# A change to a kernel

A Trainium2 kernel in raw Bass. Each change is traced through the code before it is run; then its result is given, and at the end why.

## The inputs

From the reference program:

~~~python
D_MODEL = 1024
BATCH = 1
SEQ = 512
DEPTH = 2
N_A_LAYERS = DEPTH // 2
N_B_LAYERS = DEPTH - N_A_LAYERS
HEAD_DIM = 64
SB_HEADS = D_MODEL // HEAD_DIM
NSA_HEADS = D_MODEL // HEAD_DIM
NSA_KV_GROUPS = 4
NSA_HPG = NSA_HEADS // NSA_KV_GROUPS
CMP_LEN = 32
CMP_STRIDE = 16
CMP_HIDDEN = 256
SEL_LEN = 64
SEL_TOPK = 16
WINDOW = 512
D_FF = 4 * D_MODEL
ROPE_THETA = 500000.0
ROT_DIM = HEAD_DIM // 4
Q_BLOCK = 128
NORM_EPS = 1e-5
NEG = -1e30
FORCED_SCORE = 1e6
DEPTH_2 = 1
MIX_WIDTH = D_MODEL
SWA_Q_HEADS = 8
SWA_KV_HEADS = 2
SWA_GROUP = SWA_Q_HEADS // SWA_KV_HEADS
WINDOW_2 = 128
BLOCK = 128
DIFF_HEADS = 4
DIFF_VDIM = 2 * HEAD_DIM
SWA_Q_COLS = SWA_Q_HEADS * HEAD_DIM
SWA_KV_COLS = SWA_KV_HEADS * HEAD_DIM
DIFF_QK_COLS = DIFF_HEADS * 2 * HEAD_DIM
DIFF_V_COLS = DIFF_HEADS * DIFF_VDIM
IN_COLS = SWA_Q_COLS + 2 * SWA_KV_COLS + 2 * DIFF_QK_COLS + DIFF_V_COLS
SWA_OUT = SWA_Q_HEADS * HEAD_DIM
DIFF_OUT = DIFF_HEADS * DIFF_VDIM
MEM_LEN = 256
CROSS_HEADS = 4
def setup_inputs(seed=0):
    out = dict(first_inputs(seed))
    for name, value in second_inputs(seed + 1).items():
        if name != "x":
            out[name + "_2"] = value
    return out
def setup_inputs(seed=0):
    import zlib
    import numpy as np
    out = dict(_drawn_inputs(seed))
    spreads = {}
    factors = {'kv_norm': 8.0,
     'nsa_gate_b': 4.53,
     'g_mix_2': 4.641,
     'sinks_2': 8.0,
     'lambda_q1_2': 6.379,
     'lambda_k1_2': 4.569,
     'lambda_k2_2': 4.039,
     'g_diff_2': 5.433,
     'g_cross_2': 8.0,
     'g_mem_2': 8.0,
     'g_mlp_2': 10.011,
     'g_final_2': 8.33}
    for name, (base, spread) in spreads.items():
        noise = np.random.default_rng([zlib.crc32(name.encode()), seed]).standard_normal(out[name].shape)
        drawn = base * np.exp(spread * noise) if base else spread * noise
        out[name] = __import__('jax').numpy.asarray(drawn.astype(out[name].dtype))
    for name, factor in factors.items():
        out[name] = (out[name] * factor).astype(out[name].dtype)
    return out
~~~

## The kernel

This version passes the check below. Parts that the changes do not touch are left out, as marked.

~~~python
import concourse.bass as bass
from concourse import mybir
from concourse.alu_op_type import AluOpType as ALU
from contextlib import ExitStack
import numpy as np
F32 = mybir.dt.float32
F32R = mybir.dt.float32r
I32 = mybir.dt.int32
ACT = mybir.ActivationFunctionType
AXL = mybir.AxisListType
P = 128
S = 512
D = 1024
KT = D // P
QT = S // P
MEM = 256
HD = 64
BLK = 256
# ... lines 19 to 34 left out
NBLK = 0
# ... lines 36 to 41 left out
GATE = KEYS + 8
QUERIES = (KEYS + 9, KEYS + 11, KEYS + 13, KEYS + 14)
GAINED = [KEYS, KEYS + 1, KEYS + 2, KEYS + 3, VALUES[0], VALUES[1], GATE, *QUERIES]
GAINS = ["mix0", "mlp0", "kv", "mix1", "mlp1", "final1", "mix2", "mem", "cross", "mlp2", "final2"]
LATE_PARTS = (((4, 6), (5, 6), (6, 6), (0, 7)), ((1, 7), (2, 7), (3, 7), (4, 7)), ((5, 7), (6, 7), (7, 6), (7, 7)))
def build_program(nc, dram, out):
    b = FIRST
    with ExitStack() as ctx:
# ... lines 50 to 57 left out
        def sem(name):
            return ctx.enter_context(nc.semaphore(name))
# ... lines 60 to 65 left out
        w_hi = place("w_hi", [P, 2, KT, BLK], F32R)
        w_lo = place("w_lo", [P, 2, KT, BLK], F32R)
        OOFF = base[0]
        o_hi = place("o_hi", [P, KT, S], F32R)
        o_lo = place("o_lo", [P, KT, S], F32R)
# ... lines 71 to 74 left out
        rstd = place("rstd", [P, S])
# ... lines 76 to 87 left out
        ones = place("ones", [P, P])
# ... lines 89 to 102 left out
        eps_c = place("eps_c", [P, 2])
# ... lines 104 to 165 left out
        c_v = place("c_v", [P, 2, D], at=AOFF + 24 * KB)
# ... lines 167 to 176 left out
        ps = ctx.enter_context(nc.psum_tensor("ps", [P, 8, S], F32))
        flat = ps[:, :, :].rearrange("p a b -> p (a b)")
        raw_landed = [sem("raw_landed0"), sem("raw_landed1")]
        hi_ready, split_ready = sem("hi_ready"), sem("split_ready")
        tile_done, tile_free = sem("tile_done"), sem("tile_free")
        x_landed = [sem("x_landed%d" % i) for i in range(4)]
        w_landed = [sem("w_landed%d" % i) for i in range(3)]
        wf_hi, wf_lo, sums_landed = sem("wf_hi"), sem("wf_lo"), sem("sums_landed")
        first_landed, const_landed, mem_landed, pos_landed = sem("first_landed"), sem("const_landed"), sem("mem_landed"), sem("pos_landed")
        out_stored, shifted, dup_k, dup_a = sem("out_stored"), sem("shifted"), sem("dup_k"), sem("dup_a")
        sq_ready, acc_ready, sum_done = sem("sq_ready"), sem("acc_ready"), sem("sum_done")
        std_ready, rstd_ready = sem("std_ready"), sem("rstd_ready")
        mem_hi, mem_split, mem_squared, mem_added, final1_ready = (sem(n) for n in (
            "mem_hi", "mem_split", "mem_squared", "mem_added", "final1_ready"))
        rstd_copied, xg_ready, xp_ready = (sem(n) for n in ("rstd_copied", "xg_ready", "xp_ready"))
        hhi_ready, h_ready, xn_ready = sem("hhi_ready"), sem("h_ready"), sem("xn_ready")
        hid_y, hid_hi, hid_ready, hid_scaled = sem("hid_y"), sem("hid_hi"), sem("hid_ready"), sem("hid_scaled")
        tok_made, tok_gained, tok_high, tok_ready = sem("tok_made"), sem("tok_gained"), sem("tok_high"), sem("tok_ready")
        sums_made, sums_high, plain_high, plain_ready = sem("sums_made"), sem("sums_high"), sem("plain_high"), sem("plain_ready")
# ... lines 196 to 201 stand in the diff
        c_s, c_mx, c_nm, c_p, c_rc, c_pn, c_t, c_c0, c_c1, c_pv, c_ohi, c_olo = (sem("x_" + n) for n in (
            "s", "mx", "nm", "p", "rc", "pn", "t", "c0", "c1", "pv", "ohi", "olo"))
        n_s, n_mx, n_nm, n_p, n_rc, n_pn, n_pv, n_ohi, n_olo = (sem("n_" + n) for n in (
            "s", "mx", "nm", "p", "rc", "pn", "pv", "ohi", "olo"))
        n_t, n_c0, n_c1 = sem("n_t"), sem("n_c0"), sem("n_c1")
        k_upper, n_upper = sem("k_upper"), sem("n_upper")
        b_added, b_hi, b_split, half_ready, cgel, cexp, ccmp, ccmp_done = (sem("c_" + n) for n in (
            "add", "bhi", "bsplit", "half", "gel", "exp", "cmp", "done"))
        cturned = sem("c_turned")
        part_high, part_ready, gates_turned = sem("part_high"), sem("part_ready"), sem("gates_turned")
        t_swapped, t_sines, t_cosines, t_turned = sem("t_swapped"), sem("t_sines"), sem("t_cosines"), sem("t_turned")
        gsum, g_ready, lam_s, lam_e, consts_ready = sem("gsum"), sem("g_ready"), sem("lam_s"), sem("lam_e"), sem("consts_ready")
        trig_v, trig_a = sem("trig_v"), sem("trig_a")
        r_swapped, r_sines, r_cosines, r_turned = sem("r_swapped"), sem("r_sines"), sem("r_cosines"), sem("r_turned")
        f_s, f_mx, f_snk, f_p, f_rc, f_scaled, f_a, f_t, f_c0, f_pv, f_hi, f_lo = (sem("f_" + n) for n in (
            "s", "mx", "snk", "p", "rc", "scaled", "a", "t", "c0", "pv", "hi", "lo"))
        va_turned, va_ready = sem("va_turned"), sem("va_ready")
        d_scaled_late = sem("d_scaled_late")
        d_od, d_squared, d_summed, d_log, d_rstd, d_scaled, d_turned, d_hi, d_lo = (sem("d_" + n) for n in (
            "od", "squared", "summed", "log", "rstd", "scaled", "turned", "hi", "lo"))
        def wait(eng, s, value):
            if not isinstance(value, int) or value > 0:
                eng.wait_ge(s, value)
        def f32(ap):
            return ap.bitcast(F32)
        def span(start, n):
            return bass.ds(start, n) if not isinstance(start, int) else slice(start, start + n)
        def norm(first, splits, squares, parts):
            return dict(first=first, splits=splits, squares=squares, parts=parts)
        sq, acc, acc2 = nrm[:, 0, :], nrm[:, 1, :], rstd[:, :]
        g_of = lambda name: gain[:, GAINS.index(name), :]
        x_split = lambda g: (x, S, g, h_hi, h_lo)
        NORMS = dict(
# ... lines 235 to 241 left out
            mlp2=norm(b["co"], [x_split(g_of("mlp2"))], [(x, S, None, acc)], "T"),
            final2=norm(NBLK - 4, [], [(x, S, None, acc)], "columns"))
# ... lines 244 to 258 left out
        def scalar_tile(act, name, t, squares=True, splits=True, final=None):
# ... lines 260 to 265 left out
                act.wait_ge(tile_free, 4 + 2 * k["first"] + t + 1)
            for src, n, g, hi, lo in k["splits"] if splits else []:
                act.activation(hi[:, t, 0:n], src[:, t, :], ACT.Copy, scale=1.0 if g is None else g[:, t:t + 1]).then_inc(hhi_ready, 1)
            m = len(k["squares"])
            for p, (src, n, g, into) in enumerate(k["squares"] if squares else []):
                if t > 0:
                    wait(act, acc_ready, square_free(k, name, t, p))
                act.activation((into if t == 0 else square_of(name, t, p))[:, 0:n], src[:, t, :], ACT.Square,
                               scale=1.0 if g is None else g[:, t:t + 1]).then_inc(sq_ready, 1)
        def vector_tile(dve, name, t, squares=True, splits=True):
            k = NORMS[name]
            m = len(k["splits"])
            for p, (src, n, g, hi, lo) in enumerate(k["splits"] if splits else []):
                dve.wait_ge(hhi_ready, k["h0"] + m * t + p + 1)
                if g is None:
                    dve.tensor_tensor(lo[:, t, 0:n], src[:, t, :], f32(hi[:, t, 0:n]), ALU.subtract).then_inc(h_ready, 1)
                    continue
                dve.scalar_tensor_tensor(out=lo[:, t, 0:n], in0=src[:, t, :], scalar=g[:, t:t + 1], in1=f32(hi[:, t, 0:n]),
                                         op0=ALU.mult, op1=ALU.subtract).then_inc(h_ready, 1)
            m = len(k["squares"])
            for p, (src, n, g, into) in enumerate(k["squares"] if squares else []):
                dve.wait_ge(sq_ready, k["s0"] + m * t + p + 1)
                if t > 0 and not (k["parts"] == "columns" and t == KT - 1):
                    wait(dve, acc_ready, k["a0"] + m * (t - 1) + p)
                    dve.tensor_tensor(into[:, 0:n], into[:, 0:n], square_of(name, t, p)[:, 0:n], ALU.add).then_inc(acc_ready, 1)
            if squares and k["parts"] == "double" and t == KT - 1:
                dve.wait_ge(acc_ready, k["a1"] - 1)
                dve.scalar_tensor_tensor(out=acc2, in0=acc, scalar=EPS, in1=acc2, op0=ALU.mult, op1=ALU.add).then_inc(acc_ready, 1)
        def scalar_memory(act, first, n):
            for t in range(first, first + n):
                act.wait_ge(mem_landed, 16)
                act.activation(m_hi[:, t, :], mem[:, t, :], ACT.Copy, scale=g_of("mem")[:, t:t + 1]).then_inc(mem_hi, 1)
                wait(act, mem_added, t - 1)
                act.activation((macc if t == 0 else msq)[:, :], mem[:, t, :], ACT.Square).then_inc(mem_squared, 1)
        def vector_memory(dve, first, n):
            for t in range(first, first + n):
# ... lines 302 to 305 left out
                if t > 0:
                    wait(dve, mem_added, t - 1)
                    dve.tensor_tensor(macc[:, :], macc[:, :], msq[:, :], ALU.add).then_inc(mem_added, 1)
        MEMORY_TILES = {0: (0, 2), 1: (2, 3), 2: (5, 3)}
        def tensor_root(pe, name):
            k = NORMS[name]
            wait(pe, std_ready, k["i"])
# ... lines 313 to 317 left out
            else:
                pe.wait_ge(acc_ready, k["a1"])
# ... lines 320 to 329 left out
            mm.then_inc(sum_done, 1)
        def scalar_root(act, name):
            k = NORMS[name]
            if name == "mix0":
                for t in (KT - 2, KT - 1):
                    scalar_tile(act, name, t, splits=False)
                act.wait_ge(sums_landed, 16 * len(FIRST_CONSTS))
            act.wait_ge(sum_done, k["i"] + 1)
            root = lambda dst, src, e=0: act.activation(dst, src, ACT.Sqrt, bias=eps_c[:, e:e + 1], scale=1.0 / D)
            if k["parts"] == "double":
                root(sq, ps[:, 4, :])
                root(rcol[:, :], ps[:, 6, 0:QT], 1)
                root(rstd[:, :], ps[:, 5, :], 1).then_inc(std_ready, 1)
                return
            if k["parts"] == "memory":
                root(mrstd[:, :], ps[:, 5, 0:MEM])
                root(rcol[:, 0:2], ps[:, 6, 0:2]).then_inc(std_ready, 1)
# ... lines 347 to 349 left out
            root(rstd[:, :], ps[:, 4, :]).then_inc(std_ready, 1)
        def vector_root(dve, name):
            k = NORMS[name]
            if name == "mix0":
                for t in (KT - 2, KT - 1):
                    vector_tile(dve, name, t, splits=False)
            dve.wait_ge(std_ready, k["i"] + 1)
# ... lines 357 to 359 left out
            r = mrstd if k["parts"] == "memory" else rstd
            dve.reciprocal(r[:, :], r[:, :]).then_inc(rstd_ready, 1)
            dve.wait_ge(rstd_ready, k["i"] + 1)
        def vector_final1(first, n):
            def run(dve):
                dve.wait_ge(final1_ready, 1)
# ... lines 366 to 404 stand in the diff
                                         op0=ALU.mult, op1=ALU.mult).then_inc(xn_ready, 1)
        def block_steps(eng, n, step, ahead=0):
            if n // 2 - ahead < 2:
                ahead = n // 2
            for i in range(ahead):
                step(i, 0)
                step(i, 1)
            if ahead < n // 2:
                with eng.Fori(ahead, n // 2) as i:
# ... lines 414 to 417 left out
        def gained_parts(blk):
            g = g_of("kv" if blk < GATE else "mix1")
            if blk in VALUES:
                k0 = 4 * VALUES.index(blk)
                return [(S * k, S, g[:, k0 + k:k0 + k + 1]) for k in range(4)]
            return [(BLK * k, HD if blk == GATE else BLK, g[:, k:k + 1]) for k in range(KT)]
        def of_block(w, par, at, n):
            return w[:, par, :, :].rearrange("p a b -> p (a b)")[:, at:at + n]
        def is_gained(blk):
            return isinstance(blk, int) and blk in GAINED
        def scalar_split(act, blk, par, half):
            act.wait_ge(raw_landed[par], 16 * half + 16)
            wait(act, tile_done, 2 * blk - 2)
            if is_gained(blk):
                parts = gained_parts(blk)
                for i, (at, n, g) in enumerate(parts):
                    ins = act.activation(of_block(w_hi, par, at, n), of_block(w_raw, par, at, n), ACT.Copy, scale=g)
# ... lines 435 to 438 left out
            act.activation(w_hi[:, par, :, :], w_raw[:, par, :, :], ACT.Copy).then_inc(hi_ready, 1)
        def vector_split(dve, blk, par):
            if is_gained(blk):
                parts = gained_parts(blk)
                dve.wait_ge(part_high, GAINED.index(blk) + 1)
# ... lines 444 to 450 left out
                ins.then_inc(split_ready, 1)
                return
            dve.wait_ge(hi_ready, blk + 1)
            dve.tensor_tensor(w_lo[:, par, :, :], w_raw[:, par, :, :], f32(w_hi[:, par, :, :]), ALU.subtract).then_inc(split_ready, 1)
# ... lines 455 to 462 left out
        def three(pe, o, l_hi, l_lo, r_hi, r_lo, first, last):
            pe.matmul(o, l_hi, r_hi, start=first, stop=False)
            pe.matmul(o, l_hi, r_lo, start=False, stop=False)
            return pe.matmul(o, l_lo, r_hi, start=False, stop=last)
# ... lines 467 to 478 left out
        def vector_first(dve):
            for c in range(4):
                dve.wait_ge(*((wf_hi, c + 1) if c < 3 else (hi_ready, 1)))
                dve.tensor_tensor(w_lo[:, 0, part_of_first(c), :], w_raw[:, 0, part_of_first(c), :],
                                  f32(w_hi[:, 0, part_of_first(c), :]), ALU.subtract).then_inc(wf_lo if c < 3 else split_ready, 1)
# ... lines 484 to 488 left out
        def tensor_first(pe):
            pe.wait_ge(tile_free, 2)
            for k in range(KT):
                if k % 2 == 0:
                    pe.wait_ge(*((wf_lo, k // 2 + 1) if k < 6 else (split_ready, 1)))
                pe.wait_ge(h_ready, k + 1)
                for j in (0, 1):
                    w = slice(j * P, j * P + P)
                    mm = three(pe, ps[:, j, :], w_hi[:, 0, k, w], w_lo[:, 0, k, w], h_hi[:, k, :], h_lo[:, k, :], k == 0, k == KT - 1)
                    if k == KT - 1:
                        mm.then_inc(tile_done, 1)
        def tensor_block_T(pe, blk, par, r_hi, r_lo, n, ready=None, tiles=(0, 1), root=None, order=tuple(range(KT)), last=None, inner=None,
                           midway=None, late=0):
            if is_gained(blk):
                pe.wait_ge(part_ready, GAINED.index(blk) + 1)
# ... lines 504 to 536 left out
        def tensor_block_N(pe, blk, par, plan, inner=None):
# ... lines 538 to 549 left out
        def tensor_wide(pe, blk, half, a_hi, a_lo, banks, inner=None, free_at=None):
            par = blk % 2
            wide = lambda side, k: side[:, par, :, :].rearrange("p a b -> p (a b)")[:, S * k:S * k + S]
            tiles = len(banks)
# ... lines 554 to 580 left out
        def tensor_linear_T(pe, first, n, r_hi, r_lo, tokens=S, ready=None, root=None, between=None, order=tuple(range(KT)), last=None, late=0):
# ... lines 582 to 588 left out
        def tensor_linear_N(pe, first, n, plan, between=None):
# ... lines 590 to 599 left out
        def scalar_linear(act, first, n, root=None, between=None):
# ... lines 601 to 606 left out
        def vector_linear(dve, first, n, evacuate, root=None, between=None):
# ... lines 608 to 650 left out
        SLOTS = 32
# ... lines 652 to 656 left out
        LATE = {SLOTS - 3 + n: parts for n, parts in enumerate(LATE_PARTS)}
# ... lines 658 to 665 left out
        def late_bank(first, t):
            slot, tiles = (SLOTS - 3, (4, 5, 6, 0)) if t in (4, 5, 6, 0) else (SLOTS - 2, (1, 2, 3, 7))
            return output_bank(first + slot, slot, tiles.index(t))
        def late_done_at(m, t):
            slot = {0: SLOTS - 3, 4: SLOTS - 2, 7: SLOTS - 1}.get(t)
            if slot is not None:
                return tile_done, 2 * (b["mlp%d" % m] + slot) + 2
            return late_done, 5 * m + (1, 2, 3, 5, 6).index(t) + 1
        def late_free_at(m, t):
            signal, value = late_done_at(m, t)
            return (tile_free, 4 + value) if t in (0, 4, 7) else (late_free, value)
        def tensor_mlp(pe, m, name):
# ... lines 678 to 684 left out
            def seven_products(slot):
                blk = first + slot
                par = blk % 2
# ... lines 688 to 700 left out
                pe.wait_ge(split_ready, blk + 1)
# ... lines 702 to 704 left out
                product(low + 1, 0, sums(3), tokens(1, 1)).then_inc(tile_done, 2)
            def output(slot):
                blk, v = first + slot, OUTPUT[slot]
                par, c = blk % 2, v // 2
                w = lambda side, k, i: side[:, par, :, :].rearrange("p a b -> p (a b)")[:, S * k + P * i:S * k + P * i + P]
                if v % 2 == 0:
                    pe.wait_ge(hid_ready, 16 * m + 2 * c + 2)
                pe.wait_ge(split_ready, blk + 1)
                for i in range(4):
                    if i % 2 == 0:
                        pe.wait_ge(tile_free, 2 * blk + i // 2 + 1)
                    for k in range(4):
                        o = 4 * (c % 2) + k
                        mm = three(pe, ps[:, output_bank(blk, slot, i), :], w(w_hi, k, i), w(w_lo, k, i), o_hi[:, o, :], o_lo[:, o, :],
                                   k == 0, k == 3)
                    if i % 2:
                        mm.then_inc(tile_done, 1)
            def late_output(slot):
                blk = first + slot
                par = blk % 2
                w = lambda side, k, i: side[:, par, :, :].rearrange("p a b -> p (a b)")[:, S * k + P * i:S * k + P * i + P]
                pe.wait_ge(split_ready, blk + 1)
                pe.wait_ge(tile_free, 2 * blk + 2)
                for i, (t, c) in enumerate(LATE[slot]):
                    pe.wait_ge(hid_ready, 16 * m + 2 * c + 2)
                    for k in range(4):
                        o = 4 * (c % 2) + k
                        mm = three(pe, ps[:, late_bank(first, t), :], w(w_hi, k, i), w(w_lo, k, i), o_hi[:, o, :], o_lo[:, o, :],
                                   k == 0 and (t < 4 or c == 6), k == 3 and c == 7)
                    if c == 7 and t in (0, 4, 7):
# ... lines 735 to 743 stand in the diff
                    seven_products(slot)
                else:
                    head = slot == 0
                    tensor_block_T(pe, first + slot, (first + slot) % 2, h_hi, h_lo, S, ready(name) if head else None,
                                   root=name if head else None)
        def scalar_mlp(act, m, name, following):
            first = b["mlp%d" % m]
            def hidden(slot):
# ... lines 752 to 757 left out
                act.activation(hid_buf[:, :, :], hid_buf[:, :, :], ACT.Square).then_inc(hid_y, 1)
                act.wait_ge(hid_y, n + 1)
                t = 2 * w % 8
                act.activation(o_hi[:, t:t + 2, :], hid_buf[:, :, :], ACT.Copy).then_inc(hid_hi, 1)
            def plain_quarters(slot):
                blk = first + slot
                par = blk % 2
                act.wait_ge(raw_landed[par], 16 * (blk // 2) + 16)
                act.wait_ge(tile_done, 2 * blk - 2)
                act.activation(w_hi[:, par, 4:8, :], w_raw[:, par, 4:8, :], ACT.Copy).then_inc(plain_high, 1)
                act.activation(quarter(0, 0, w_hi[:, par, :, :]), quarter(0, 0, w_raw[:, par, :, :]), ACT.Copy).then_inc(plain_high, 1)
# ... lines 769 to 774 left out
            def copy_product(slot):
                n = SEVENS * m + HIDDEN[slot] - PLAIN
                act.wait_ge(product_done, n + 1)
                act.activation(first_product[:, :], ps[:, extra_bank(slot) + 1, 0:BLK], ACT.Copy).then_inc(product_copied, 1)
            def gained():
                g = NORMS[name]["splits"][0][2]
                act.wait_ge(tok_made, 4 * m + 1)
                for k in range(4):
                    ins = act.activation(tok_raw[:, 0, k, :], tok_raw[:, 0, k, :], ACT.Copy, scale=g[:, k:k + 1])
# ... lines 784 to 788 left out
            for slot in range(SLOTS):
# ... lines 790 to 792 left out
                elif blk + 1 < NBLK:
# ... lines 794 to 796 left out
                if slot == 4 and following == "final2":
# ... lines 798 to 801 left out
                    sums(slot + 1)
                if seven(slot):
                    copy_product(slot)
                if slot == 1:
                    gained()
# ... lines 807 to 814 stand in the diff
                blk = first + slot
                par = blk % 2
                n = SEVENS * m + HIDDEN[slot] - PLAIN
                raw, hi, lo = (w[:, par, :, :] for w in (w_raw, w_hi, w_lo))
                dve.wait_ge(raw_landed[par], 16 * (blk // 2) + 16)
                dve.wait_ge(tile_done, 2 * blk - 2)
                dve.tensor_tensor(sum_raw[:, 0, :, :], quarter(1, 0, raw), quarter(1, 1, raw), ALU.add).then_inc(sums_made, 1)
# ... lines 822 to 834 left out
                dve.tensor_tensor(sum_lo[:, 3, :, :], sum_raw[:, 3, :, :], f32(sum_hi[:, 3, :, :]), ALU.subtract).then_inc(split_ready, 1)
            def add_products(slot):
# ... lines 837 to 840 left out
                two = lambda bank: ps[:, bank, :].rearrange("p (a b) -> p a b", a=2)
                twice = lambda ap: ap.unsqueeze(1).broadcast_to([P, 2, BLK])
                dve.wait_ge(hid_ready, 16 * m + HIDDEN[slot])
                dve.wait_ge(product_copied, n + 1)
                dve.wait_ge(tile_done, 2 * blk + 2)
                dve.tensor_tensor(q[:, 0:2, :], two(low), twice(first_product[:, :]), ALU.add).then_inc(product_added, 1)
                dve.wait_ge(product_added, 3 * n + 1)
                dve.tensor_tensor(q[:, 2, :], ps[:, c, BLK:2 * BLK], q[:, 1, :], ALU.add).then_inc(product_added, 1)
                dve.wait_ge(product_added, 3 * n + 2)
                dve.tensor_tensor(q[:, 1:4:2, :], twice(ps[:, c, 0:BLK]), q[:, 1:3, :], ALU.add).then_inc(product_added, 1)
                dve.wait_ge(product_added, 3 * n + 3)
                dve.tensor_tensor(q[:, 1:3, :], two(low + 1), q[:, 1:3, :], ALU.add).then_inc(tile_free, 2)
                dve.wait_ge(tile_free, 4 + 2 * blk + 2)
                dve.scalar_tensor_tensor(out=hid_buf[:, :, :], in0=hid_buf[:, :, :], scalar=0.0,
                                         in1=rstd[:, :].unsqueeze(1).broadcast_to([P, 2, S]),
                                         op0=ALU.max, op1=ALU.mult).then_inc(hid_scaled, 1)
            def plain_hidden(slot):
                blk = first + slot
                wait(dve, hid_ready, 16 * m + HIDDEN[slot])
                for j in (0, 1):
                    dve.wait_ge(tile_done, 2 * blk + j + 1)
                    dve.scalar_tensor_tensor(out=hid_buf[:, j, :], in0=ps[:, 2 * (blk % 2) + j, :], scalar=0.0, in1=rstd[:, :],
                                             op0=ALU.max, op1=ALU.mult).then_inc(tile_free, 1)
            def hidden_low(slot):
# ... lines 865 to 867 left out
                dve.tensor_tensor(o_lo[:, t:t + 2, :], hid_buf[:, :, :], f32(o_hi[:, t:t + 2, :]), ALU.subtract).then_inc(hid_ready, 1)
            def output(slot):
                blk, v = first + slot, OUTPUT[slot]
                for i in (0, 2):
                    t, bank = 4 * (v % 2) + i, output_bank(blk, slot, i)
                    dve.wait_ge(tile_done, 2 * blk + i // 2 + 1)
                    dve.tensor_tensor(x[:, t:t + 2, :], ps[:, bank:bank + 2, :], x[:, t:t + 2, :], ALU.add).then_inc(tile_free, 1)
            def late_output(t):
# ... lines 876 to 881 stand in the diff
                dve.wait_ge(acc_ready, NORMS[name]["a1"])
                dve.tensor_tensor(tok_raw[:, 0, :, :], x[:, 0:4, BLK:2 * BLK], x[:, 0:4, 0:BLK], ALU.subtract).then_inc(tok_made, 1)
            def token_sums():
                dve.wait_ge(tok_gained, m + 1)
                for i, (k0, side, take) in ((2, (4, 1, 0)), (1, (0, 0, 2)), (3, (4, 0, 2))):
                    if i == 1:
                        dve.wait_ge(tok_made, 4 * m + 2)
                    for k in range(4):
                        ins = dve.scalar_tensor_tensor(out=tok_raw[:, i, k, :], in0=x_part(k0 + k, side), scalar=g[:, k0 + k:k0 + k + 1],
# ... lines 891 to 897 left out
            for slot in range(SLOTS):
                blk = first + slot
                late = 4 * (slot - SLOTS + 2)
                if late >= 0:
                    late_output(late)
                if late > 0:
                    vector_tile(dve, following, late - 1, splits=False)
                if seven(slot + 1):
                    sums_and_lows(slot + 1)
                elif blk + 1 < NBLK:
# ... lines 908 to 917 left out
                if seven(slot):
                    add_products(slot)
                elif slot in HIDDEN:
                    plain_hidden(slot)
                elif slot in OUTPUT:
# ... lines 923 to 934 stand in the diff
            return S * h + HD * n if n < 8 else 2 * S + P * h + HD * (n - 8)
        def turn_half(pe, h, at, tile):
            rows, to = slice(HD * h, HD * h + HD), flat[:, 4 * S + at:4 * S + at + HD]
            mm = pe.transpose(to, tile[rows, :], ident[rows, rows])
            return mm
# ... lines 940 to 942 left out
        def by_halves(bank):
            return bank.rearrange("p (a b) -> p a b", a=2)
# ... lines 945 to 1012 left out
        def scalar_sb(act):
            def beta(k):
                wait(act, k_t, k - 2)
                for i in (0, 1):
                    t, at, w = segment(k, i)
                    act.wait_ge(k_s, 2 * k + i + 1)
                    bank = score_bank(k) + 2 * i
                    act.activation(left_of(k)[:, :, at:at + w], ps[:, bank:bank + 2, 0:w], ACT.Sigmoid,
                                   scale=-HD ** -0.5).then_inc(k_left, 1)
            def copy(k):
                act.wait_ge(k_t, k + 1)
                wait(act, k_pv, k - 1)
                act.activation(leftT[:, k % 2, :, :].rearrange("p a b -> p (a b)"), flat[:, 4 * S:4 * S + 10 * P],
                               ACT.Copy, bias=-1.0).then_inc(k_c, 1)
            def high(k):
                if k >= 0 and k % 2:
                    act.wait_ge(k_pv, k + 1)
                    act.activation(o_hi[:, k // 2, :], ps[:, 7, :], ACT.Copy).then_inc(k_hi, 1)
# ... lines 1031 to 1090 left out
        def tensor_cross(pe):
# ... lines 1092 to 1109 left out
            def values(h):
# ... lines 1111 to 1118 left out
                for mt in range(2):
                    for j in range(2):
                        if h < SPLIT_VALUES:
                            cols = slice(P * mt, P * mt + P)
# ... lines 1123 to 1146 left out
        def scalar_cross(act):
            def expo(h):
                act.wait_ge(c_nm, h + 1)
                wait(act, c_t, h - 1)
                for t in range(QT):
                    ins = act.activation(x_probs[:, h % 2, t, :], ps[:, SCORE_BANK + t // 2, MEM * (t % 2):MEM * (t % 2) + MEM], ACT.Exp,
                                         scale=MEM ** -0.5, bias=x_bias[:, h, t:t + 1], accum_out=x_sum[:, h, t:t + 1])
# ... lines 1154 to 1258 left out
        ND, NF = 8, 16
# ... lines 1260 to 1263 left out
        def bank(n, i, e):
# ... lines 1265 to 1388 left out
        def scalar_mixed(act):
            def expo(n):
# ... lines 1391 to 1393 left out
                for i in (0, 1):
                    t, at, k0, w = part(n, i)
                    end = at + w + (n >= ND)
                    for e in (0, 1):
                        ins = act.activation(weights_of(n)[:, e, at:end], weights_of(n)[:, e, at:end], ACT.Exp, scale=-1.0,
                                             bias=f_min[:, n % 4, e, i:i + 1], accum_out=f_sum[:, n % 4, e, i:i + 1])
# ... lines 1400 to 1447 left out
        def vector_mixed(dve):
# ... lines 1449 to 1495 left out
            def scale_diff():
                dve.wait_ge(d_rstd, 1)
                for h in (0, 1):
                    tiles = od[:, h, :].rearrange("p (a b) -> p a b", a=QT)
# ... lines 1500 to 1539 left out
        def pool_mixed(pool):
# ... lines 1541 to 1548 left out
            for n in range(NF):
# ... lines 1550 to 1569 left out
                if n in (11, 12):
                    h = n - 9
                    pool.wait_ge(d_rstd, 1)
                    tiles = od[:, h, :].rearrange("p (a b) -> p a b", a=QT)
# ... lines 1574 to 1687 left out
        def scalar_nsa(act):
            def expo(n):
# ... lines 1690 to 1695 left out
                for i in (0, 1):
                    t, at, w = segment(half, i)
                    for e in (0, 1):
                        ins = act.activation(probs_of(n)[:, e, at:at + w], probs_of(n)[:, e, at:at + w], ACT.Exp, scale=-1.0,
                                             bias=n_min[:, n % 4, e, i:i + 1], accum_out=n_sum[:, n % 4, e, i:i + 1])
# ... lines 1701 to 1798 left out
        def pool_nsa(pool):
            def scale(n):
# ... lines 1801 to 1976 left out
        def vector_trig(dve, table):
            done = [10 * table]
            def link(ins):
                done[0] += 1
                ins.then_inc(trig_v, 1)
                dve.wait_ge(trig_v, done[0])
# ... lines 1983 to 2007 left out
        def vector_consts(dve):
# ... lines 2009 to 2016 left out
            dve.tensor_scalar(neglam[:, :], lams[:, 4:5], -LAM_INIT, None, ALU.add).then_inc(lam_s, 1)
            dve.tensor_scalar(nsink[:, :], sinks[:, :], -1.0, None, ALU.mult).then_inc(lam_s, 1)
            dve.tensor_scalar(gdiff[:, :], gdiff[:, :], 1.0 - LAM_INIT, None, ALU.mult).then_inc(lam_s, 1)
            dve.tensor_tensor(gain12[:, :], g_of("final1"), g_of("mix2"), ALU.mult).then_inc(lam_s, 1)
            dve.wait_ge(lam_s, 7)
            dve.engine_nop().then_inc(consts_ready, 1)
        def scalar_consts(act):
            act.wait_ge(lam_s, 2)
            act.activation(lams[:, 2:4], lams[:, 0:2], ACT.Exp).then_inc(lam_e, 1)
        GATE_BANK = 4
        def tensor_gate_block(pe):
            par = GATE % 2
            pe.wait_ge(part_ready, GAINED.index(GATE) + 1)
            pe.wait_ge(tile_free, 2 * GATE + 1)
            for k in range(KT):
                if k == KT // 2:
                    pe.wait_ge(split_ready, GATE + 1)
                mm = three(pe, ps[0:HD, 2 * par, :], w_hi[:, par, k, 0:HD], w_lo[:, par, k, 0:HD], h_hi[:, k, :], h_lo[:, k, :],
                           k == 0, k == KT - 1)
            mm.then_inc(tile_done, 2)
# ... lines 2037 to 2041 left out
        def vector_gates(dve):
# ... lines 2043 to 2045 left out
            dve.tensor_tensor(gates[:, :, :], turned, gb, ALU.add).then_inc(gsum, 1)
# ... lines 2047 to 2051 left out
        def _(sp):
            for i in range(4):
                if i > 1:
                    sp.wait_ge(x_landed[i - 2], 16)
                sp.dma_start(x[:, 2 * i:2 * i + 2, :], dram["xT"][:, 2 * i:2 * i + 2, :]).then_inc(x_landed[i], 16)
                if i > 0:
                    sp.dma_start(w_raw[:, 0, part_of_first(i), :], dram["wstream"][0, :, part_of_first(i), :]).then_inc(
                        w_landed[i] if i < 3 else raw_landed[0], 16)
            for name, t in FIRST_CONSTS:
                sp.dma_start(full(t), dram[name]).then_inc(sums_landed, 16)
            sp.wait_ge(x_landed[2], 16)
            sp.dma_start(w_raw[:, 1, :, :], dram["wstream"][1]).then_inc(raw_landed[1], 16)
            for u in (0, 1):
                sp.wait_ge(split_ready, u + 1)
                sp.dma_start(w_raw[:, u, :, :], dram["wstream"][2 + u]).then_inc(raw_landed[u], 16)
            for name, t in CONSTS:
                sp.dma_start(full(t), dram[name]).then_inc(const_landed, 16)
            with sp.Fori(2, NBLK // 2) as i:
# ... lines 2070 to 2079 stand in the diff
            pool_sb(pool)
            pool_compress(pool)
            pool_nsa(pool)
            pool.wait_ge(tile_free, 4 + 2 * b["in"])
            pool.dma_start(rope_i[:, :], dram["positions"]).then_inc(pos_landed, 16)
            pool.wait_ge(trig_a, 2)
# ... lines 2086 to 2097 left out
        def _(pe):
            stick_scores, stick_rest, last = tensor_sb(pe)
# ... lines 2100 to 2129 left out
            first_scores, second_scores, sparse_rest, last = tensor_nsa(pe)
# ... lines 2131 to 2136 left out
            tensor_linear_T(pe, b["nsa_o"], 4, o_hi, o_lo, ready=(n_olo, 0, 1), last=last, late=1)
# ... lines 2138 to 2144 left out
            first_scores, second_scores, mixed_rest, last = tensor_mixed(pe)
# ... lines 2146 to 2148 left out
            tensor_linear_T(pe, b["out"], 4, o_hi, o_lo, ready=lambda k: (f_lo, k + 1) if k < 4 else (d_lo, k - 3),
                            order=(4, 5, 6, 7, 0, 1, 2, 3), last=last, late=1)
            tensor_linear_T(pe, b["ckv"], 4, m_hi, m_lo, tokens=MEM, ready=(mem_split, 0, 1), root="mem",
                            between={1: lambda pe: tensor_root(pe, "cross")})
            for q in range(4):
                tensor_wide(pe, b["ckv"] + 4 + q, q % 2, m_hi, m_lo, (2 * (q // 2), 2 * (q // 2) + 1))
            between, last = tensor_cross(pe)
# ... lines 2156 to 2162 stand in the diff
            act.dma_start(w_raw[:, 0, part_of_first(0), :], dram["wstream"][0, :, part_of_first(0), :]).then_inc(w_landed[0], 16)
            act.preload_act_table_set("sqrt_and_others")
            act.wait_ge(first_landed, 16)
            scalar_first(act)
            def with_steps(first, more=None):
                def run(act):
# ... lines 2169 to 2215 left out
            expo(0)
            expo(1)
            mixed_rest()
            scalar_residual(act, "cross")
            scalar_linear(act, b["ckv"], 8, root="mem", between={1: lambda act: scalar_root(act, "cross")})
# ... lines 2221 to 2233 stand in the diff
            for _ in range(4):
                dve.engine_nop().then_inc(tile_free, 1)
            dve.wait_ge(first_landed, 16)
            vector_first(dve)
            def with_steps(first, more=None):
# ... lines 2239 to 2247 left out
            for q in range(4):
# ... lines 2249 to 2254 left out
                for j in (0, 1) if q % 2 else ():
                    dve.wait_ge(tile_done, 2 * blk + j + 1)
# ... lines 2257 to 2264 left out
            def queries(q, tiles=(0, 1)):
                for j in tiles:
                    dve.wait_ge(tile_done, 2 * QUERIES[q] + j + 1)
# ... lines 2268 to 2276 left out
            for j, bank in enumerate((0, 6)):
                dve.wait_ge(tile_done, 2 * VALUES[1] + j + 1)
# ... lines 2279 to 2283 left out
            dve.wait_ge(tile_done, 2 * GATE + 2)
            dve.tensor_tensor(gates_T[:, :], ps[0:HD, 2 * (GATE % 2), :], rstd[0:HD, :], ALU.mult).then_inc(tile_free, 2)
# ... lines 2286 to 2324 left out
            dve.reciprocal(sq, sq).then_inc(final1_ready, 1)
# ... lines 2326 to 2331 left out
            def wide_values(j):
                dve.wait_ge(tile_done, 2 * blk + j + 1)
# ... lines 2334 to 2340 left out
            dve.wait_ge(xn_ready, KT)
            vector_residual(dve, "cross")
            key_rows = lambda i, u, j, bank: dve.tensor_tensor(mk_raw[:, 2 * i + u, j, :], ps[:, bank, 0:MEM], mrstd[:, :], ALU.mult)
            vector_linear(dve, b["ckv"], 4, key_rows, root="mem",
                          between={3: lambda dve: vector_root(dve, "cross")})
            for q in range(4):
# ... lines 2347 to 2349 left out
                    dve.engine_nop().then_inc(tile_free, 2)
                for j in (0, 1) if q % 2 else ():
                    dve.wait_ge(tile_done, 2 * blk + j + 1)
                    dve.tensor_scalar(c_v[:, j, S * (q // 2):S * (q // 2) + S], ps[:, 2 * (q // 2) + j, :], rcol[:, j:j + 1], None,
                                      ALU.mult).then_inc(tile_free, 1)
# ... lines 2355 to 2361 stand in the diff
def mlp_blocks(w1, w2):
    hidden = weight_blocks(w1)
    output = [np.ascontiguousarray(w2[S * c:S * c + S, S * half:S * half + S].reshape(4, P, S).transpose(1, 0, 2)).reshape(P, KT, BLK)
              for c in range(8) for half in (0, 1)]
    out = hidden[:3]
    for n in range(13):
        out += [output[n], hidden[3 + n]]
    for parts in LATE_PARTS:
        part = [w2[S * c:S * c + S, P * t:P * t + P].reshape(4, P, P).transpose(1, 0, 2) for t, c in parts]
        out.append(np.ascontiguousarray(np.concatenate(part, axis=2)).reshape(P, KT, BLK))
# ... lines 2372 to 2450 left out
~~~

## The check

Each version is built for the chip and then run in the instruction-level simulator with its race detector on. The run must end, and the outputs must be finite and agree with the reference within bounds. A version can fail by a data race, a semaphore race, a deadlock, NaN or inf, wrong values, a read of memory that it has not written, or a refusal by the build. The simulator fills memory that was never written with NaN and refuses most reads of bytes that still belong to an earlier tile.

## Change 1, to the kernel above

~~~diff
--- before.py
+++ after.py
@@ -196,6 +196,7 @@
         product_done, product_copied, product_added = sem("product_done"), sem("product_copied"), sem("product_added")
         warm_ready = sem("warm_ready")
         late_done, late_free = sem("late_done"), sem("late_free")
+        early_half_done, early_half_added = sem("early_half_done"), sem("early_half_added")
         k_mask, k_s, k_left, k_scan, k_scaled, k_step, k_shi, k_slo, k_t, k_c, k_pv, k_hi, k_lo = (sem("k_" + n) for n in (
             "mask", "s", "left", "scan", "scaled", "step", "shi", "slo", "t", "c", "pv", "hi", "lo"))
         inputs_high, inputs_low = sem("inputs_high"), sem("inputs_low")
@@ -366,39 +367,52 @@
                 vector_place(dve, "final1", sq, first, n)
             return run
         POOL_TILES = (0, 1)
-        SP_STORES = (2, 4, 6, 7)
-        ACT_STORES = (3, 0, 5, 1)
+        BEFORE_LAST_SUM, BEHIND_LAST_SUM = (2, 3, 4, 5), (6, 7)
+        FINAL_BANK = (7, 6)
+        tokens_of = lambda half: slice(BLK * half, BLK * half + BLK)
         IDLE_BANK = 7
         def tensor_idle(pe, rows, n):
             for _ in range(n):
                 pe.matmul(ps[:, IDLE_BANK, :], rows[:, 0:P], rows, start=True, stop=True)
-        def tensor_final(pe):
-            k = NORMS["final2"]
+        def tensor_final_sums(pe, half):
+            k, cols = NORMS["final2"], tokens_of(half)
             wait(pe, std_ready, k["i"])
             pe.wait_ge(acc_ready, k["a1"])
-            pe.matmul(ps[:, 4, :], ones[:, :], acc, start=True, stop=False)
-            pe.wait_ge(sq_ready, k["s0"] + KT)
-            pe.matmul(ps[:, 4, :], ones[:, :], sq, start=False, stop=True).then_inc(sum_done, 1)
-        def scalar_final(act):
-            act.wait_ge(sum_done, NORMS["final2"]["i"] + 1)
-            act.activation(ps[:, 5, :], ps[:, 4, :], ACT.Ln, bias=eps_c[:, 0:1], scale=1.0 / D).then_inc(std_ready, 1)
-            act.wait_ge(std_ready, NORMS["final2"]["i"] + 1)
-            act.activation(ps[:, 6, :], ps[:, 5, :], ACT.Exp, scale=-0.5).then_inc(rstd_ready, 1)
-            act.activation(rstd[:, :], ps[:, 5, :], ACT.Exp, scale=-0.5).then_inc(rstd_copied, 1)
-        def vector_final(dve):
-            dve.wait_ge(rstd_ready, NORMS["final2"]["i"] + 1)
-            for t in range(KT):
-                if t not in POOL_TILES:
-                    dve.scalar_tensor_tensor(out=x[:, t, :], in0=x[:, t, :], scalar=g_of("final2")[:, t:t + 1], in1=ps[:, 6, :],
-                                             op0=ALU.mult, op1=ALU.mult).then_inc(xn_ready, 1)
+            pe.matmul(ps[:, 4 + half, cols], ones[:, :], acc[:, cols], start=True, stop=False)
+        def tensor_final_half(pe, half):
+            k, cols = NORMS["final2"], tokens_of(half)
+            pe.wait_ge(sq_ready, k["s0"] + KT + half)
+            pe.matmul(ps[:, 4 + half, cols], ones[:, :], sq[:, cols], start=False, stop=True).then_inc(sum_done, 1)
+        def scalar_final_half(act, half, added):
+            k, cols, root_bank = NORMS["final2"], tokens_of(half), 6 - 2 * half
+            act.wait_ge(acc_ready, k["a1"])
+            act.wait_ge(*added)
+            act.activation(sq[:, cols], x[:, KT - 1, cols], ACT.Square).then_inc(sq_ready, 1)
+            act.wait_ge(sum_done, k["i"] + half + 1)
+            act.activation(ps[:, root_bank, cols], ps[:, 4 + half, cols], ACT.Ln, bias=eps_c[:, 0:1], scale=1.0 / D).then_inc(std_ready, 1)
+            act.wait_ge(std_ready, k["i"] + half + 1)
+            act.activation(ps[:, FINAL_BANK[half], cols], ps[:, root_bank, cols], ACT.Exp, scale=-0.5).then_inc(rstd_ready, 1)
+            act.activation(rstd[:, cols], ps[:, root_bank, cols], ACT.Exp, scale=-0.5).then_inc(rstd_copied, 1)
+        def vector_final_half(dve, half, tiles):
+            cols = tokens_of(half)
+            dve.wait_ge(rstd_ready, NORMS["final2"]["i"] + half + 1)
+            for t in tiles:
+                dve.scalar_tensor_tensor(out=x[:, t, cols], in0=x[:, t, cols], scalar=g_of("final2")[:, t:t + 1], in1=ps[:, FINAL_BANK[half], cols],
+                                         op0=ALU.mult, op1=ALU.mult).then_inc(xn_ready, 1)
         def pool_final(pool):
             for n, t in enumerate(POOL_TILES):
                 pool.wait_ge(sq_ready, NORMS["final2"]["s0"] + t + 1)
                 pool.tensor_scalar(x[:, t, :], x[:, t, :], g_of("final2")[:, t:t + 1], None, ALU.mult).then_inc(xg_ready, 1)
-            pool.wait_ge(rstd_copied, 1)
             pool.wait_ge(xg_ready, len(POOL_TILES))
-            for t in POOL_TILES:
-                pool.tensor_tensor(x[:, t, :], x[:, t, :], rstd[:, :], ALU.mult).then_inc(xp_ready, 1)
+            for half in (0, 1):
+                cols = tokens_of(half)
+                pool.wait_ge(rstd_copied, half + 1)
+                for t in POOL_TILES:
+                    pool.tensor_tensor(x[:, t, cols], x[:, t, cols], rstd[:, cols], ALU.mult).then_inc(xp_ready, 1)
+        def store(eng, t, n, half):
+            cols = tokens_of(half)
+            eng.dma_start(out[:, t:t + n, cols], x[:, t:t + n, cols]).then_inc(out_stored, 16)
+        STORES = 10
         def vector_place(dve, name, root, first=0, n=KT):
             for t in range(first, first + n):
                 dve.scalar_tensor_tensor(out=x[:, t, :], in0=x[:, t, :], scalar=g_of(name)[:, t:t + 1], in1=root,
@@ -735,9 +749,41 @@
                         mm.then_inc(tile_done, 2)
                     elif c == 7:
                         mm.then_inc(late_done, 1)
+            def last_output(slot):
+                blk = first + slot
+                par = blk % 2
+                w = lambda side, k, i: side[:, par, :, :].rearrange("p a b -> p (a b)")[:, S * k + P * i:S * k + P * i + P]
+                pe.wait_ge(split_ready, blk + 1)
+                pe.wait_ge(tile_free, 2 * blk + 2)
+                pe.wait_ge(hid_ready, 16 * m + 16)
+                for i in (0, 1):
+                    t, c = LATE[slot][i]
+                    for k in range(4):
+                        o = 4 * (c % 2) + k
+                        mm = three(pe, ps[:, late_bank(first, t), :], w(w_hi, k, i), w(w_lo, k, i), o_hi[:, o, :], o_lo[:, o, :],
+                                   False, k == 3)
+                    mm.then_inc(late_done, 1)
+                def last_tile(half, begin, end):
+                    bank, cols = late_bank(first, KT - 1 if half == 0 else 1), tokens_of(half)
+                    for n in range(begin, end):
+                        i, k = 2 + n // 4, n % 4
+                        o = 4 * (LATE[slot][i][1] % 2) + k
+                        mm = three(pe, ps[:, bank, cols], w(w_hi, k, i), w(w_lo, k, i), o_hi[:, o, cols], o_lo[:, o, cols],
+                                   n == 0, n == 7)
+                    return mm
+                last_tile(0, 0, 8).then_inc(early_half_done, 1)
+                tensor_final_sums(pe, 0)
+                pe.wait_ge(*late_free_at(m, 1))
+                last_tile(1, 0, 3)
+                tensor_final_half(pe, 0)
+                tensor_final_sums(pe, 1)
+                last_tile(1, 3, 8).then_inc(tile_done, 2)
+                tensor_final_half(pe, 1)
             for slot in range(SLOTS):
                 if slot in OUTPUT:
                     output(slot)
+                elif slot == SLOTS - 1 and name == "mlp2":
+                    last_output(slot)
                 elif slot in LATE:
                     late_output(slot)
                 elif seven(slot):
@@ -807,8 +853,12 @@
                 if slot == 2:
                     tokens_high()
                 if slot >= SLOTS - 2:
-                    for t in range(4 * (slot - SLOTS + 2), 4 * (slot - SLOTS + 2) + 4):
+                    last = 4 * (slot - SLOTS + 2) + 4
+                    for t in range(last - 4, min(last, KT - 1) if following == "final2" else last):
                         scalar_tile(act, following, t, final=late_free_at(m, t))
+            if following == "final2":
+                scalar_final_half(act, 0, (early_half_added, 1))
+                scalar_final_half(act, 1, late_free_at(m, KT - 1))
         def vector_mlp(dve, m, name, following):
             first = b["mlp%d" % m]
             def sums_and_lows(slot):
@@ -876,6 +926,11 @@
                 dve.wait_ge(*late_done_at(m, t))
                 dve.tensor_tensor(x[:, t, :], ps[:, late_bank(first, t), :], x[:, t, :],
                                   ALU.add).then_inc(late_free_at(m, t)[0], 2 if t in (0, 4, 7) else 1)
+            def last_tile(half, done, added, n):
+                cols = tokens_of(half)
+                dve.wait_ge(*done)
+                dve.tensor_tensor(x[:, KT - 1, cols], ps[:, late_bank(first, KT - 1 if half == 0 else 1), cols], x[:, KT - 1, cols],
+                                  ALU.add).then_inc(added, n)
             g = NORMS[name]["splits"][0][2]
             x_part = lambda k, side: x[:, k, BLK * side:BLK * side + BLK]
             def token_difference():
@@ -923,12 +978,20 @@
                     output(slot)
                 if late >= 0:
                     vector_tile(dve, following, late, squares=False)
-                    for t in range(late + 1, late + 4):
+                    for t in range(late + 1, min(late + 4, KT - 1) if following == "final2" else late + 4):
                         late_output(t)
                         vector_tile(dve, following, t - 1, splits=False)
                         vector_tile(dve, following, t, squares=False)
-                if late == 4:
+                if late == 4 and following == "final2":
+                    vector_tile(dve, following, KT - 2, splits=False)
+                elif late == 4:
                     vector_tile(dve, following, KT - 1, splits=False)
+            if following == "final2":
+                last_tile(0, (early_half_done, 1), early_half_added, 1)
+                vector_final_half(dve, 0, BEFORE_LAST_SUM)
+                last_tile(1, late_done_at(m, KT - 1), tile_free, 2)
+                vector_final_half(dve, 0, BEHIND_LAST_SUM)
+                vector_final_half(dve, 1, BEFORE_LAST_SUM + BEHIND_LAST_SUM)
         TURN_ORDER = tuple((h, (n + 8 * (1 - h)) % 10) for n in range(10) for h in (0, 1))
         LAST_OF_SHARED, FIRST_OF_SHARED = (0, 9), (1, 8)
         def half_at(h, n):
@@ -2070,10 +2133,21 @@
                 for u in (0, 1):
                     sp.wait_ge(split_ready, 2 * i + u - 1)
                     sp.dma_start(w_raw[:, u, :, :], dram["wstream"][2 * i + u]).then_inc(raw_landed[u], 16)
-            for t in SP_STORES:
-                sp.wait_ge(xn_ready, KT + t - len(POOL_TILES) + 1)
-                sp.dma_start(out[:, t, :], x[:, t, :]).then_inc(out_stored, 16)
-            sp.wait_ge(out_stored, 16 * KT)
+            sp.wait_ge(xn_ready, KT + 2)
+            store(sp, 2, 2, 0)
+            sp.wait_ge(xn_ready, KT + 4)
+            store(sp, 4, 2, 0)
+            sp.wait_ge(xp_ready, 2)
+            store(sp, 0, 2, 0)
+            sp.wait_ge(xn_ready, KT + 6)
+            store(sp, 6, 2, 0)
+            sp.wait_ge(xn_ready, KT + 7)
+            store(sp, 2, 1, 1)
+            sp.wait_ge(xn_ready, KT + 10)
+            store(sp, 4, 2, 1)
+            sp.wait_ge(xn_ready, KT + 11)
+            store(sp, 6, 1, 1)
+            sp.wait_ge(out_stored, 16 * STORES)
         @block.gpsimd
         def _(pool):
             pool.wait_ge(const_landed, 16 * len(CONSTS))
@@ -2156,7 +2230,6 @@
             tensor_linear_T(pe, b["cq"], 4, h_hi, h_lo, ready=ready("cross"), between=between)
             tensor_linear_T(pe, b["co"], 4, o_hi, o_lo, ready=lambda k: (c_olo, k // 2 + 1), last=last, late=2)
             tensor_mlp(pe, 2, "mlp2")
-            tensor_final(pe)
         @block.scalar
         def _(act):
             act.dma_start(full(gain), dram["gains"]).then_inc(first_landed, 16)
@@ -2221,13 +2294,12 @@
             scalar_linear(act, b["cq"], 4, between=scalar_cross(act))
             scalar_residual(act, "mlp2")
             scalar_mlp(act, 2, "mlp2", "final2")
-            scalar_final(act)
-            for t in ACT_STORES:
-                if t in POOL_TILES:
-                    act.wait_ge(xp_ready, POOL_TILES.index(t) + 1)
-                else:
-                    act.wait_ge(xn_ready, KT + t - len(POOL_TILES) + 1)
-                act.dma_start(out[:, t, :], x[:, t, :]).then_inc(out_stored, 16)
+            act.wait_ge(xn_ready, KT + 8)
+            store(act, 3, 1, 1)
+            act.wait_ge(xp_ready, 4)
+            store(act, 0, 2, 1)
+            act.wait_ge(xn_ready, KT + 12)
+            store(act, 7, 1, 1)
         @block.vector
         def _(dve):
             dve.memset(f32(warm[:, :]), 0.0).then_inc(warm_ready, 1)
@@ -2355,7 +2427,6 @@
             vector_linear(dve, b["cq"], 4, to_T(dve, q_raw), between=vector_cross(dve))
             vector_residual(dve, "mlp2")
             vector_mlp(dve, 2, "mlp2", "final2")
-            vector_final(dve)
 def weight_blocks(w):
     n = w.shape[1] // BLK
     return [np.ascontiguousarray(w[:, BLK * i:BLK * (i + 1)].reshape(KT, P, BLK).transpose(1, 0, 2)) for i in range(n)]
~~~

### Trace

1. Hunks in order.
- Two semaphores are added, `early_half_done` and `early_half_added`.
- The final norm is split into token halves 0:256 and 256:512. It touches banks 4 to 7, `sq`, `acc`, `rstd`, `x`, and `sq_ready`, `sum_done`, `std_ready`, `rstd_ready`, `rstd_copied`, `xn_ready`, `xp_ready`.
- `tensor_mlp` gets `last_output` for slot 31 of mlp2.
- `scalar_mlp` stops its tile loop at tile 6 and calls `scalar_final_half` twice.
- `vector_mlp` gets `last_tile`, shortens its loops and adds the final scaling.
- The SP and ACT store lists change, with `STORES = 10`. The calls of `tensor_final`, `scalar_final` and `vector_final` go.

2. Work of slot 31. `LATE[31]` is ((5,7),(6,7),(7,6),(7,7)). For i = 0, 1 `last_output` multiplies tiles 5 and 6 with `start=False`. The old expression `k == 0 and (t < 4 or c == 6)` also gives False there, since their chunk 6 was started in slot 29. In `last_tile`, n = 0..3 gives i = 2, c = 6, o = 0..3; n = 4..7 gives i = 3, c = 7, o = 4..7. Start is at n = 0 and stop at n = 7. The ranges 0:3 and 3:8 cover the second half once. `hid_ready` 16m+16 equals the old wait for c = 7, namely 16m+2·7+2. The sums are complete.

3. Signals of slot 31. Tiles 5 and 6 each raise `late_done`, reaching 5m+4 and 5m+5 as `late_done_at` expects. `tile_done` rises by 2 on `last_tile(1, 3, 8)`. Vector adds half 1 after `late_done_at(m, 7)` and raises `tile_free` by 2, the value `late_free_at(m, 7)` names. The first half uses only the new pair, once each. No count drifts.

4. Could the half products meet other bank users? `output_bank` is left out, so its numbers are not visible. Half 0 goes into tile 7's own bank, under the old wait `tile_free >= 2*blk+2`. Half 1 goes into tile 1's bank behind `pe.wait_ge(*late_free_at(m, 1))`, which vector raises when it has read that tile. Vector reads half 0 from tile 7's bank while PE writes tile 1's bank, and these two are different indices of slot 30. That access is ordered or on another bank.

5. The sum banks are 4 and 5. `tensor_final_sums` waits `acc_ready` a1, which comes after tile 6's add, so tiles 0 to 6 have left PSUM. Suppose tile 7's bank is 5: `tensor_final_sums(pe, 1)` stands behind `tensor_final_half(pe, 0)`, which waits `sq_ready` s0+8, and that square waits `early_half_added`. Vector is then done with it. Suppose tile 1's bank is 4 or 5: `last_tile(1)` starting in bank 4 would clear the has_written bits of the open sum, because the Trainium skill's PSUM page says first_mm clears the whole bank. Tile 1 is index 0 of block first+30. The SP loop over `NBLK // 2` pairs suggests an even NBLK, hence an even block, and plain blocks of even parity begin at `2 * (blk % 2)` = 0. That points to bank 0 but is not shown by a printed line. This stays as the residual risk.

6. Interleaved groups otherwise: bank 4 is opened, part of the tile 1 bank, bank 4 closed, bank 5 opened, the tile 1 bank closed, bank 5 closed. With distinct banks no start clears a sum still in use. PE matmuls start and complete in program order, so a signal on the last one covers its group.

7. ACT chain, half 0. It waits a1 and `early_half_added`, squares x[7, 0:256] into `sq`, and raises `sq_ready` to s0+8: tiles 0..6 gave seven. Does `sq` still have a reader? Tile 6's add is complete at a1. Then `sum_done` i+1, Ln from bank 4 into 6, wait `std_ready` i+1, Exp into bank 7, Exp into `rstd[:, 0:256]`. Half 1: `sq_ready` s0+9, `sum_done` i+2, Ln from bank 5 into 4, `std_ready` i+2, Exp into bank 6 cols 256:512.

8. Collisions in that chain. While ACT reads bank 4 in half 0, PE works in tile 1's bank or bank 5. While vector reads bank 7 for half 0, ACT is on 6, then 5 and 4, then 4 and 6. Vector reads bank 6 only after `rstd_ready` i+2, when ACT's remaining activation reads bank 4. PE's last write is bank 5, completed before `sum_done` i+2. Each pair is on separate banks or signalled.

9. Vector loops. Slot 30: `min(4, 7)` gives tiles 1, 2, 3. Slot 31: tile 4 out, tile 3 accumulated, then tiles 5 and 6 with 4 and 5 accumulated, and afterwards `vector_tile(..., KT - 2)` accumulates 6. That is six adds for tiles 1..6, the columns form's count. The removed tile 7 call did no add. Scalar tiles are 0..3, then 4..6. Mlp0 and mlp1 take the unchanged branches.

10. Is there a cycle? PE publishes half 0, then needs a1 (vector, scalar, tiles up to 6), then tile 1 free, then `sq_ready` s0+8, which needs vector's `last_tile(0)`; that needs only `early_half_done`. Vector then waits `rstd_ready` i+1, which needs PE's `tensor_final_half(0)` and ACT. PE goes on to `tile_done` with no further need of vector; vector adds half 1, ACT squares it, PE closes bank 5. The order drains.

11. In-place scaling of `x`. Vector's read of x[7, 0:256] after its own write is covered through `early_half_added`, ACT, PE and `rstd_ready`; the second half goes through `tile_free` to `rstd_ready` i+2. Squares of tiles 2..6 are finished by s0+8, so overwriting is safe. Each DVE operation has a single PSUM tensor input, as the skill's rule of one asks.

12. Pool. It multiplies tiles 0 and 1 by the gain after their squares, waits `xg_ready` 2, then takes half h after `rstd_copied` h+1. ACT writes `rstd[:, 256:512]` while Pool reads 0:256, which are disjoint bytes. Old readers of `rstd` in mlp2 precede `early_half_added` on the vector queue and fed `hid_ready`, so the overwrite follows them. Pool operands are all SBUF.

13. Stores. `xn_ready` beyond KT: tiles 2, 3, 4, 5 half 0 are 1..4; 6, 7 are 5, 6; half 1 tiles 2..7 are 7..12. SP waits 2, 4, 6, 7, 10, 11 for (2,3), (4,5), (6,7), 2, (4,5), 6. ACT waits 8 and 12 for 3 and 7. `xp_ready` 2 and 4 cover the Pool pair. That is seven plus three DMAs, 160 increments, awaited in full. Both halves cover all eight tiles.

14. Resources: the visible semaphores number roughly 150, two more fit in the 256 on the core, of which some are reserved. The names `early_half_*` and `FINAL_BANK` are defined before use. No SBUF is added. Square, Ln and Exp were all already used at this tail; the table placement lines are left out.

15. Weighing: no fault follows from the printed lines. The riskiest access is the half 1 product in tile 1's bank, closed by `pe.wait_ge(*late_free_at(m, 1))`, provided that bank is not 4 or 5. The forecast is that the version passes.

Verdict before the run: it passes the check (chance of passing: 86 in 100).

### Result

The version passed the check. It also gave the right result on a Trainium2 chip.

## Why change 1 passed

A near version failed with a data race:

~~~text
PsumBankConflict: PSUM bank conflict (core 0): Activation READ(ps) and the earlier PE WRITE(ps) both use PSUM bank 4, partitions 0-31, and nothing orders them: the earlier instruction is PE instruction #11127 and engine Activation is only synchronized with PE instructions through #11126.
Prior Instruction I-12916 :  PE Matmult wait:S[acc_ready]>=63 out=[dt.float32@ps_set+2304:[[4096, 128], [1, 256]]] in=[dt.float32@nrm_57_set+768:[[1024, 128], [1, 256]], dt.float32@ones_70_set:[[128, 128], [1, 128]]] start_tensor_calc=True stop_tensor_calc=False tile_size=(128, 128) tile_position=(0, 0) 
[cut]
~~~

From that version to this one:

~~~diff
--- before.py
+++ after.py
@@ -369,4 +369,5 @@
         POOL_TILES = (0, 1)
         BEFORE_LAST_SUM, BEHIND_LAST_SUM = (2, 3, 4, 5), (6, 7)
+        FINAL_BANK = (7, 6)
         tokens_of = lambda half: slice(BLK * half, BLK * half + BLK)
         IDLE_BANK = 7
@@ -378,24 +379,24 @@
             wait(pe, std_ready, k["i"])
             pe.wait_ge(acc_ready, k["a1"])
-            pe.matmul(ps[:, 4, cols], ones[:, :], acc[:, cols], start=True, stop=False)
+            pe.matmul(ps[:, 4 + half, cols], ones[:, :], acc[:, cols], start=True, stop=False)
         def tensor_final_half(pe, half):
             k, cols = NORMS["final2"], tokens_of(half)
             pe.wait_ge(sq_ready, k["s0"] + KT + half)
-            pe.matmul(ps[:, 4, cols], ones[:, :], sq[:, cols], start=False, stop=True).then_inc(sum_done, 1)
+            pe.matmul(ps[:, 4 + half, cols], ones[:, :], sq[:, cols], start=False, stop=True).then_inc(sum_done, 1)
         def scalar_final_half(act, half, added):
-            k, cols = NORMS["final2"], tokens_of(half)
+            k, cols, root_bank = NORMS["final2"], tokens_of(half), 6 - 2 * half
             act.wait_ge(acc_ready, k["a1"])
             act.wait_ge(*added)
             act.activation(sq[:, cols], x[:, KT - 1, cols], ACT.Square).then_inc(sq_ready, 1)
             act.wait_ge(sum_done, k["i"] + half + 1)
-            act.activation(ps[:, 6, cols], ps[:, 4, cols], ACT.Ln, bias=eps_c[:, 0:1], scale=1.0 / D).then_inc(std_ready, 1)
+            act.activation(ps[:, root_bank, cols], ps[:, 4 + half, cols], ACT.Ln, bias=eps_c[:, 0:1], scale=1.0 / D).then_inc(std_ready, 1)
             act.wait_ge(std_ready, k["i"] + half + 1)
-            act.activation(ps[:, 7, cols], ps[:, 6, cols], ACT.Exp, scale=-0.5).then_inc(rstd_ready, 1)
-            act.activation(rstd[:, cols], ps[:, 6, cols], ACT.Exp, scale=-0.5).then_inc(rstd_copied, 1)
+            act.activation(ps[:, FINAL_BANK[half], cols], ps[:, root_bank, cols], ACT.Exp, scale=-0.5).then_inc(rstd_ready, 1)
+            act.activation(rstd[:, cols], ps[:, root_bank, cols], ACT.Exp, scale=-0.5).then_inc(rstd_copied, 1)
         def vector_final_half(dve, half, tiles):
             cols = tokens_of(half)
             dve.wait_ge(rstd_ready, NORMS["final2"]["i"] + half + 1)
             for t in tiles:
-                dve.scalar_tensor_tensor(out=x[:, t, cols], in0=x[:, t, cols], scalar=g_of("final2")[:, t:t + 1], in1=ps[:, 7, cols],
+                dve.scalar_tensor_tensor(out=x[:, t, cols], in0=x[:, t, cols], scalar=g_of("final2")[:, t:t + 1], in1=ps[:, FINAL_BANK[half], cols],
                                          op0=ALU.mult, op1=ALU.mult).then_inc(xn_ready, 1)
         def pool_final(pool):
~~~

Half 0 ends while half 1 begins. PE issues `tensor_final_half(pe, 0)`, whose `sum_done` releases ACT's Ln, and goes straight on to `tensor_final_sums(pe, 1)`. That matmul waits only on `std_ready` and `acc_ready`, never on ACT's read. What keeps it legal is `ps[:, 4 + half, cols]`: half 1 sums in bank 5 while ACT reads bank 4.

The near version used `ps[:, 4, cols]` for both halves. Its message shows this: the write at ps+2304 is 4·512 + 256, bank 4, columns 256 on, start True, stop False, waiting `acc_ready`. It is PE #11127, and ACT is synchronised only through #11126, evidently the matmul that raised `sum_done`; the reader is likely the half 0 Ln. The columns are disjoint, but the PSUM page's rule, which decides the case, is per bank and quadrant.

The other bank changes guard the next overlap. Vector may still read bank 7 for half 0, tiles 6 and 7, when ACT writes the half 1 Exp; `FINAL_BANK = (7, 6)` separates them. With bank 6 holding that result, `root_bank` 4 keeps ACT's later `rstd` read off the bank vector reads. One shared bank 7 would likely conflict too (not run).

The trace in hindsight. Step 8 decided it, comparing ACT's read of bank 4 with PE in bank 5; step 6 lists the matmul order. 

Two closures were thinner than worded. Step 8's "Each pair is on separate banks or signalled" leaves out ACT writing banks 6 and 7 while PE fills tile 1's bank. Step 5 tests tile 7's bank only against 5, though `tensor_final_sums(pe, 0)` writes bank 4 without waiting for vector's half 0 read. Both rest on the left-out `output_bank`, as does the guess of bank 0 for tile 1. The clean run settles that these accesses do not conflict in the simulator, and the right chip result shows no damage from them there; neither gives the bank numbers.

To carry over. When a PSUM reduction is split into column halves so that one half is read while the next is summed, check that the halves use different banks, since disjoint columns of one bank still collide; then check the same for each later intermediate.
